# Start-up schedule and priority margins of a planner-ordered 15-product fast matmul with tanh gating

A Trainium2 kernel in Tile, reviewed for correctness before it was run.

## The reference

~~~python
import numpy as np
def setup_inputs():
    batch, m, k, n = 16, 512, 1024, 768
    return {
        "x": np.random.randn(batch, m, k).astype(np.float32),
        "w1": np.random.randn(k, n).astype(np.float32),
        "w2": np.random.randn(k, n).astype(np.float32),
    }
def reference(x: np.ndarray, w1: np.ndarray, w2: np.ndarray) -> np.ndarray:
    y1 = np.matmul(x, w1)
    y2 = np.matmul(x, w2)
    return (np.tanh(y1) * y2).astype(np.float32)
import numpy as _np_drawn
_drawn = setup_inputs
def setup_inputs():
    _np_drawn.random.seed(238801550)
    return _drawn()
~~~

## The kernel before

This version gave wrong values:

~~~text
output 0 (16, 512, 768): relative error 1.016e-01 (under 2e-2 is asked for); farthest at (13, 232, 128): -70.59603881835938 for 71.29731750488281
~~~

~~~python
from contextlib import ExitStack
import concourse.bass as bass
import concourse.tile as tile
from concourse import mybir
from concourse._compat import with_exitstack
from concourse.masks import make_identity
ACT = mybir.ActivationFunctionType
ALU = mybir.AluOpType
A_SUMS = (
    (10, 2, 8, "sub"), (3, 1, 2, "add"), (34, 32, 2, "sub"), (35, 34, 1, "sub"), (11, 3, 8, "sub"),
    (51, 16, 35, "add"), (15, 11, 4, "sub"), (31, 16, 15, "sub"), (63, 31, 32, "add"), (21, 10, 31, "add"),
)
B_SUMS = (
    (48, 32, 16, "sub"), (5, 1, 4, "add"), (36, 32, 4, "sub"), (6, 4, 2, "sub"), (37, 1, 36, "sub"),
    (24, 8, 16, "add"), (45, 37, 8, "sub"), (18, 16, 2, "sub"), (29, 5, 24, "sub"), (27, 29, 6, "sub"),
    (26, 2, 24, "sub"),
)
C_OPS = (
    ("p10", "p", (), "c0", 32, 8, True),
    ("p1", "p", (), "c1", 3, 24, True),
    ("p6", "p", (), "c3", 15, 5, True),
    ("p7", "p", (), "c4", 16, 1, True),
    ("copy376", "copy", ("p7",), "s376", "c4", -1),
    ("add312", "add", ("copy376", "p6"), "c5", "c3", "s376", (1, 1)),
    ("p9", "p", ("add312",), "c5", 31, 37, False),
    ("seed56", "seed", ("p9",), "c6", "c5", 1),
    ("p8", "p", ("seed56",), "c6", 21, 36, False),
    ("copy56", "copy", ("p8",), "s56", "c6", -1),
    ("add64", "add", ("copy376", "p10"), "s64", "c0", "s376", (-1, 1)),
    ("t2", "t", ("add64",), 2, "s64", -1),
    ("p14", "p", ("p9", "seed56"), "c5", 63, 32, False),
    ("th2", "th", ("p14",), 2, "c5", 1),
    ("mh2", "mh", ("p14", "th2"), 2, "c5", 1),
    ("p12", "p", ("add64", "p10"), "c0", 35, 26, False),
    ("copy191", "copy", ("p12",), "s191", "c0", -1),
    ("p11", "p", ("copy191", "p12"), "c0", 34, 18, False),
    ("copy63", "copy", ("p11",), "s63", "c0", -1),
    ("p0", "p", ("copy63", "p11"), "c0", 1, 27, False),
    ("t0", "t", ("p0",), 0, "c0", 1),
    ("add2", "add", ("copy63", "p1"), "c2", "c1", "s63", (1, 1)),
    ("m0", "m", ("add2", "t0"), 0, "c2", 1),
    ("add60", "add", ("copy56", "p0"), "c7", "c0", "s56", (1, -1)),
    ("p4", "p", ("add60",), "c7", 10, 45, False),
    ("copy60", "copy", ("p4",), "s60", "c7", -1),
    ("add8", "add", ("copy60", "p6"), "s8", "c3", "s60", (1, 1)),
    ("t1", "t", ("add8",), 1, "s8", 1),
    ("add128", "add", ("copy191", "p1"), "c10", "c1", "s191", (1, 1)),
    ("p13", "p", ("add128",), "c10", 51, 2, False),
    ("m2", "m", ("p13", "t2"), 2, "c10", 1),
    ("p5", "p", ("add128", "add2", "p1"), "c1", 11, 29, False),
    ("add52", "add", ("add128", "add2", "copy60", "p5"), "c1", "c1", "s60", (1, 1)),
    ("seed16", "seed", ("add52",), "c9", "c1", -1),
    ("p2", "p", ("seed16",), "c9", 4, 6, False),
    ("m1", "m", ("p2", "t1"), 1, "c9", 1),
    ("p3", "p", ("add52", "seed16"), "c1", 8, 48, False),
    ("add4", "add", ("copy56", "p3"), "c8", "c1", "s56", (-1, 1)),
    ("th0", "th", ("add4",), 0, "c8", 1),
    ("mh0", "mh", ("add4", "th0"), 0, "c8", 1),
    ("th1", "th", ("p3",), 1, "c1", 1),
    ("mh1", "mh", ("p3", "th1"), 1, "c1", 1),
)
PE_ORDER = "7 0+ 13+ 6 10 4+ 5+ 9 12 1 14 3+ 2+ 11 8"
FIRST_ORDER = "7 10 1 12 6 11 9 14 8"
LAST_ORDER = "0 13 4 5 3 2"
class Planner:
    LATENCY = {"pe": 0.2, "act": 0.14, "dve": 0.13, "pool": 0.2, "sp": 1.6, "cast": 2.2}
    def __init__(self, n_banks):
        self.ops, self.strict, self.chains = {}, [], {}
        self.bank_free = [(0.0, b) for b in range(n_banks)]
        self.partial = set(range(n_banks))
        self.next = {}
    def op(self, name, engines, due, needs, fn, *args, behind=(), issued=(), chains=(), xfer=0.0, latency=None, seeds=False,
           lands=None):
        assert name not in self.ops, name
        self.ops[name] = dict(engines=engines, due=due, needs=[n for n in needs if n], behind=[n for n in behind if n], issued=[n for n in issued if n], fn=fn, args=args,
                              chains=chains, xfer=xfer, latency=latency, seeds=seeds, lands=lands)
        for c in chains:
            self.chains.setdefault(c, {"left": 0, "bank": None, "end": 0.0})["left"] += 1
    def backward(self, margin):
        users = {n: [] for n in self.ops}
        for n, o in self.ops.items():
            for m in o["needs"]:
                users[m].append(n)
        done, stack = {}, []
        for root in self.ops:
            stack.append((root, False))
            while stack:
                n, ready = stack.pop()
                if n in done:
                    continue
                if not ready:
                    stack.append((n, True))
                    stack.extend((u, False) for u in users[n] if u not in done)
                    continue
                o = self.ops[n]
                due = [1e6 if o["due"] is None else o["due"]]
                if "pe" not in o["engines"]:
                    cost = min(o["engines"].values()) + o["xfer"] + margin.get(n[0], 0.2)
                    due += [done[u] - cost for u in users[n]]
                done[n] = min(due)
        for n, o in self.ops.items():
            o["due"] = done[n]
            for m in o["behind"]:
                users[m].append(n)
            for m in o["issued"]:
                self.next.setdefault(m, []).append(n)
        self.users = users
    def fitting(self, o):
        return [e for e in self.bank_free if not o["seeds"] or e[1] not in self.partial]
    def pick(self, e, options, lag):
        first = min(options)[0]
        s, due, n = min((o for o in options if o[0] <= first + 0.02), key=lambda o: o[1])
        if e in ("pe", "sp"):
            return s, due, n
        until = s + self.ops[n]["engines"][e]
        urgent = [o for o in options if s < o[0] < until and o[1] < due and o[1] + lag < until
                  and due + lag > o[0] + self.ops[o[2]]["engines"][e]]
        return min(urgent, key=lambda o: o[1]) if urgent else (s, due, n)
    def run(self):
        free = {"pe": 0.0, "act": 0.0, "dve": 0.0, "pool": 0.0, "sp": 0.0}
        bandwidth = 1.25
        left = {n: len(o["needs"] + o["behind"] + o["issued"]) for n, o in self.ops.items()}
        ready_at, end, engine_of, start_of = dict.fromkeys(self.ops, 0.0), {}, {}, {}
        ready = {e: [] for e in free}
        def release(n):
            for e in self.ops[n]["engines"]:
                ready[e].append(n)
        for n in self.ops:
            if not left[n]:
                release(n)
        position, lag = 0, 0.0
        strict = set(self.strict)
        while len(end) < len(self.ops):
            best = None
            for e, names in ready.items():
                options = []
                for n in names:
                    if n in strict and n != self.strict[position]:
                        continue
                    o = self.ops[n]
                    s = max(free[e], ready_at[n])
                    new = [c for c in o["chains"] if self.chains[c]["bank"] is None]
                    if new:
                        fit = self.fitting(o)
                        if not fit:
                            continue
                        s = max(s, min(fit)[0])
                    options.append((s, o["due"], n))
                if not options:
                    continue
                s, due, n = self.pick(e, options, lag)
                if best is None or s < best[0]:
                    best = s, e, n
            assert best, ("stuck", [(n, self.ops[n]["needs"]) for n in self.strict[position:position + 3]])
            s, e, n = best
            o = self.ops[n]
            for c in o["chains"]:
                if self.chains[c]["bank"] is None:
                    entry = min(self.fitting(o))
                    self.bank_free.remove(entry)
                    self.chains[c]["bank"] = entry[1]
                    if not o["seeds"]:
                        (self.partial.add if c[0] == "T" else self.partial.discard)(entry[1])
            f = s + o["engines"][e]
            free[e] = f
            if o["lands"]:
                done = o["lands"]
                bandwidth = max(bandwidth, done - 1.6)
            elif o["xfer"]:
                bandwidth = max(bandwidth, f) + o["xfer"]
                done = bandwidth + (o["latency"] or self.LATENCY["cast" if e == "pool" else "sp"])
            else:
                done = f
            end[n], engine_of[n], start_of[n] = done, e, s
            for k in o["engines"]:
                ready[k].remove(n)
            if n in strict:
                position += 1
                lag = s - o["due"]
            for c in o["chains"]:
                chain = self.chains[c]
                chain["end"] = max(chain["end"], done + self.LATENCY[e])
                chain["left"] -= 1
                if not chain["left"]:
                    self.bank_free.append((chain["end"], chain["bank"]))
            for u in self.next.get(n, ()):
                ready_at[u] = max(ready_at[u], f)
                left[u] -= 1
                if not left[u]:
                    release(u)
            for u in self.users[n]:
                same = e in ("act", "dve", "pe") and e in self.ops[u]["engines"]
                slack = 1.0 if n in self.ops[u]["behind"] and self.ops[u]["xfer"] else 0.0
                ready_at[u] = max(ready_at[u], done + slack + (0.06 if same else 0.05 if o["xfer"] or o["lands"] else self.LATENCY[e]))
                left[u] -= 1
                if not left[u]:
                    release(u)
        self.end, self.engine_of, self.start_of = end, engine_of, start_of
        return sorted(self.ops, key=lambda n: start_of[n])
def shared_landings(rings, start, latency):
    now, left, place, landed = start, {}, [0] * len(rings), {}
    while any(p < len(r) for p, r in zip(place, rings)):
        active = [j for j, r in enumerate(rings) if place[j] < len(r) and r[place[j]][1] <= now]
        waiting = [r[place[j]][1] for j, r in enumerate(rings) if place[j] < len(r) and r[place[j]][1] > now]
        if not active:
            now = min(waiting)
            continue
        step = min([left.get(j, rings[j][place[j]][2]) * len(active) for j in active] + [t - now for t in waiting])
        now += step
        for j in active:
            left[j] = left.get(j, rings[j][place[j]][2]) - step / len(active)
            if left[j] < 1e-6:
                landed[rings[j][place[j]][0]] = now + latency[j]
                place[j] += 1
                del left[j]
    return landed
@with_exitstack
def kernel_body(
    ctx: ExitStack,
    tc: tile.TileContext,
    x: bass.AP,
    w1: bass.AP,
    w2: bass.AP,
    out: bass.AP,
):
    nc = tc.nc
    P = 128
    B, M, K = x.shape
    _, N = w1.shape
    KO = K // P
    KH = KO // 2
    MT = B * M // P
    F = 512
    G = N - F
    HEAD = 4
    TRIPLES = (MT - HEAD) // 3
    BY_PE = HEAD + 3
    LOW, HIGH = 512.0, 1024.0
    XT_BUFS, S_BUFS, O_BUFS, C_BUFS = 12, 2, 12, 2
    WARM = 18
    AHEAD = 3
    bf16, f16, f32, i32 = mybir.dt.bfloat16, mybir.dt.float16, mybir.dt.float32, mybir.dt.int32
    xf = x.flatten_outer_dims().rearrange("(mt p) k -> mt p k", p=P)
    of = out.flatten_outer_dims().rearrange("(mt p) n -> mt p n", p=P)
    wr = [w.rearrange("(ko ki) n -> ki ko n", ki=P) for w in (w1, w2)]
    fast = ExitStack()
    flags = ctx.enter_context(tc.tile_pool(name="flags", bufs=1))
    bad = flags.tile([P, 1], i32, name="bad")
    once = fast.enter_context(tc.tile_pool(name="once", bufs=1))
    pspool = fast.enter_context(tc.tile_pool(name="ps", bufs=1, space=bass.MemoryType.PSUM))
    banks = [pspool.tile([P, F], f32, name=f"bank{i}") for i in range(8)]
    n_sums = MT + 2 * KO
    sums = once.tile([P, n_sums], f32, name="sums")
    good = once.tile([P, n_sums], f32, name="good")
    count = once.tile([P, 1], bf16, name="count")
    held = once.tile([P, 1], f32, name="held")
    junk = once.tile([P, K], f16, name="junk")
    ones = once.tile([P, P], f32, name="ones")
    ident = once.tile([P, P], f32, name="ident")
    ident_h = once.tile([P, P], f16, name="ident_h")
    wh = once.tile([P, KO, 2 * N], f16, name="wh")
    wsum = {v: once.tile([P, KH, F], f16, name=f"b{v}") for v, *_ in B_SUMS}
    x0 = once.tile([P, K], f32, name="x0")
    S_NAMES = [o[3] for o in C_OPS if o[1] in ("copy", "add") and o[3][0] == "s"]
    arena = once.tile([P, len(S_NAMES) * C_BUFS * F], f32, name="arena")
    SLOTS = len(S_NAMES) * C_BUFS
    c_bufs = {(s, j): arena[:, (n * C_BUFS + j) * F:(n * C_BUFS + j + 1) * F]
              for n, s in enumerate(S_NAMES) for j in range(C_BUFS)}
    s_bufs = {(v, j): once.tile([P, KH, P], f16, name=f"s{v}_{j}") for v, *_ in A_SUMS for j in range(S_BUFS)}
    o_bufs = [once.tile([P, N], f32, name=f"o{j}") for j in range(O_BUFS)]
    xt_bufs = [once.tile([P, KO, P], f16, name=f"xT{j}") for j in range(XT_BUFS)]
    xt_kept = once.tile([P, KO, P], f16, name="xT_kept")
    xh_bufs = [once.tile([P, K], f16, name=f"xh{j}") for j in range(6)]
    def xh_place(mt):
        if mt < BY_PE:
            return mt - 1
        if mt < 15:
            return (mt - BY_PE) % 3
        return (3, 2, 0, 1)[(mt - 15) % 4]
    def xh_before(mt):
        return next((m for m in range(mt - 1, 0, -1) if xh_place(m) == xh_place(mt)), None)
    pin = tc.keep_in_program_order
    engine = {"dve": nc.vector, "act": nc.scalar, "pool": nc.gpsimd, "sp": nc.sync}
    plan = Planner(8)
    op = plan.op
    def bank(chain):
        return banks[plan.chains[chain]["bank"]]
    BLOCK = {"a": 0, "g": F, "b": 2 * F}
    slices = [("a", k) for k in range(KO)] + [(s, k) for s in "gb" for k in (0, 4, 1, 5, 2, 6, 3, 7)]
    def wf(s, k, n=1):
        j = slices.index((s, k)) % SLOTS
        return arena[:, j * F:(j + n) * F]
    def w_cols(s, k):
        return wh[:, k, BLOCK[s]:BLOCK[s] + F]
    def xh(mt):
        return xh_bufs[xh_place(mt)]
    def xt(mt):
        return xt_kept if mt == HEAD - 1 else xt_bufs[mt % XT_BUFS]
    def half(h):
        return slice(h * KH * P, (h + 1) * KH * P)
    def load_x0(e, h):
        pin(nc.sync.dma_start(x0[:, half(h)], xf[0][:, half(h)]))
    def load_w(e, s, k, t=None):
        if s == "g":
            pin(nc.sync.dma_start(wf(s, k, 2).rearrange("p (h t n) -> p h t n", h=2, t=2)[:, :, t, :],
                                  wr[t].rearrange("p (h q) n -> p h q n", h=2)[:, :, k, F:]))
        elif s == "a":
            pin(nc.sync.dma_start(wf(s, k), wr[0][:, k, :F]))
        else:
            pin(nc.gpsimd.dma_start(w_cols(s, k), wr[1][:, k, :F]))
    def load_x(e, mt, h=None):
        cols = slice(0, K) if h is None else half(h)
        pin(nc.gpsimd.dma_start(xh(mt)[:, cols], xf[mt][:, cols]))
    def copy(e, dst, src):
        if e == "act":
            pin(nc.scalar.copy(dst, src))
        else:
            pin(engine[e].tensor_copy(dst, src))
    def cast_w(e, s, k):
        copy(e, w_cols(s, k), wf(s, k))
    def t_bank(mt, chain):
        b = bank(chain)
        return b if mt == 0 else b.bitcast(f16)[:, :F]
    def transpose_pe(e, mt, h, chain):
        src, one = (x0, ident) if mt == 0 else (xh(mt), ident_h)
        for k in range(KH):
            pin(nc.tensor.transpose(t_bank(mt, chain)[:, k * P:(k + 1) * P],
                                    src[:, (h * KH + k) * P:(h * KH + k + 1) * P], one))
    def evacuate(e, mt, h, chain):
        copy(e, xt(mt)[:, h * KH:(h + 1) * KH, :].rearrange("p k m -> p (k m)"), t_bank(mt, chain))
    def transpose(e, mt):
        pin(nc.sync.dma_start_transpose(xt(mt), xh(mt)))
    def abs_sum(e, src, column, scale=1.0):
        pin(nc.scalar.activation(junk[:, :src.shape[-1]], src, ACT.Abs, scale=scale,
                                 accum_out=sums[:, column:column + 1]))
    def abs_x(e, mt):
        abs_sum(e, xh(mt) if mt else x0, mt)
    def abs_w(e, t, k):
        abs_sum(e, wh[:, k, t * N:(t + 1) * N], MT + t * KO + k, K / N)
    def w_block(v, ks):
        if v in wsum:
            return wsum[v][:, ks, :]
        bit = v.bit_length() - 1
        lo = BLOCK["abg"[bit % 3]]
        return wh[:, bit // 3 * KH + ks.start:bit // 3 * KH + ks.stop, lo:lo + F]
    def w_rhs(v, k):
        return w_block(v, slice(k, k + 1))[:, 0, :]
    OP = {"add": ALU.add, "sub": ALU.subtract}
    def w_sum(e, v, a, b, how, ks):
        pin(engine[e].tensor_tensor(w_block(v, ks), w_block(a, ks), w_block(b, ks), OP[how]))
    def x_operand(i, v):
        if v & (v - 1):
            return s_bufs[v, i % S_BUFS]
        bit = v.bit_length() - 1
        return xt(HEAD + 3 * i + bit // 2)[:, bit % 2 * KH:(bit % 2 + 1) * KH, :]
    def x_sum(e, i, v, a, b, how):
        pin(engine[e].tensor_tensor(x_operand(i, v), x_operand(i, a), x_operand(i, b), OP[how]))
    def out_tile(mt):
        return o_bufs[mt % O_BUFS]
    def store(e, mt, lo=0, n=N):
        pin(nc.sync.dma_start(of[mt][:, lo:lo + n], out_tile(mt)[:, lo:lo + n]))
    def mm(e, chain, mt, k, rhs, first):
        pin(nc.tensor.matmul(bank(chain), xt(mt)[:, k, :], rhs, start=first, stop=k == KO - 1, skip_group_check=True))
    def plain_tanh(e, mt, lo, n, chain, at):
        pin(nc.scalar.activation(out_tile(mt)[:, lo:lo + n], bank(chain)[:, at:at + n], ACT.Tanh))
    def plain_mul(e, mt, lo, n, chain, at):
        o = out_tile(mt)[:, lo:lo + n]
        pin(nc.vector.tensor_tensor(o, o, bank(chain)[:, at:at + n], ALU.mult))
    def place(i, name):
        if name[0] == "c":
            return bank((i, name))
        return c_bufs[name, i % C_BUFS]
    def product(e, i, dst, a, b, begins):
        for k in range(KH):
            pin(nc.tensor.matmul(place(i, dst), x_operand(i, a)[:, k, :], w_rhs(b, k),
                                 start=begins and k == 0, stop=k == KH - 1, skip_group_check=True))
    def c_copy(e, i, dst, src, sign):
        pin(nc.scalar.activation(place(i, dst), place(i, src), ACT.Copy, scale=float(sign)))
    def c_add(e, i, dst, src, other, signs):
        a, b = place(i, src), place(i, other)
        if signs == (-1, 1):
            a, b = b, a
        pin(nc.vector.tensor_tensor(place(i, dst), a, b, ALU.add if signs == (1, 1) else ALU.subtract))
    def c_tanh(e, i, r, src, lo, n, sign):
        pin(nc.scalar.activation(out_tile(HEAD + 3 * i + r)[:, lo:lo + n], place(i, src)[:, :n], ACT.Tanh,
                                 scale=float(sign)))
    def c_mul(e, i, r, src, lo, n, at):
        o = out_tile(HEAD + 3 * i + r)[:, lo:lo + n]
        pin(nc.vector.tensor_tensor(o, o, place(i, src)[:, at:at + n], ALU.mult))
    def flag_1(e):
        pin(nc.vector.tensor_scalar(good, sums, HIGH, None, ALU.is_le))
    def flag_2(e):
        pin(nc.vector.scalar_tensor_tensor(good, sums, LOW, good, ALU.is_ge, ALU.mult))
    def flag_3(e):
        with nc.allow_low_precision(reason="whole numbers under 256"):
            pin(nc.vector.tensor_reduce(count, good, mybir.AxisListType.X, ALU.add))
    def flag_4(e):
        pin(nc.tensor.matmul(bank("flag")[:, :8], ones.bitcast(bf16)[:, 1:2 * P:2], count.to_broadcast([P, 8]), start=True, stop=True))
    def flag_5(e):
        pin(nc.vector.tensor_scalar(bad, bank("flag")[:, :1], float(P * n_sums) * 2.0 ** -12, None, ALU.not_equal))
    def gate(e, s, k):
        pin(nc.gpsimd.tensor_copy(held, w_cols(s, k)[:, :1]))
    MM = 0.2158
    SLOT = KH * MM
    CAST = {"a": {"dve": 0.37}, "g": {"act": 0.495}}
    START = 27.6
    ORIGIN = START - 6 * SLOT
    position = {}
    for n, entry in enumerate(PE_ORDER.split()):
        for i in range(TRIPLES):
            position["p" + entry.rstrip("+"), i] = (i + (entry[-1] == "+")) * 15 + n
    for n, p in enumerate(FIRST_ORDER.split()):
        position["p" + p, 0] = 6 + n
    for n, p in enumerate(LAST_ORDER.split()):
        position["p" + p, TRIPLES - 1] = TRIPLES * 15 + n
    sequence = sorted((z, i, p) for (p, i), z in position.items())
    slot_of = {(i, p): ORIGIN + z * SLOT for z, i, p in sequence}
    plan.strict = [f"{p}.{i}" for _, i, p in sequence]
    XW, XX = 0.655, 1.4
    on_sp = ["x00"] + [f"a{k}" for k in range(KO)] + [f"g{k}{t}" for k in range(KH) for t in range(2)]
    on_sp.insert(4, "x01")
    on_pool = [f"x{mt}{h}" for h in range(2) for mt in (1, 2, 3)]
    late = [f"b{k}" for s, k in slices if s == "b"]
    rows_in = (HEAD + 2, HEAD, HEAD + 1)
    GATE = ("g", 1)
    rings = [[(n, 0.75, 0.655) for n in on_sp],
             [(n, 1.5 + 0.6 * j, 0.68) for j, n in enumerate(on_pool)] + [(n, 17.5 + 0.6 * j, 0.68) for j, n in enumerate(late)] +
             [(f"x{mt}", 22.5 + 0.6 * j, XX) for j, mt in enumerate(rows_in)]]
    lands = shared_landings(rings, 0.75, (2.1, 2.6))
    for n, what in enumerate(on_sp):
        before = [f"L{on_sp[n - 1]}"] if n else []
        if what[0] == "x":
            op(f"L{what}", {"sp": 0.05}, 0.1 * n - 100, [], load_x0, int(what[2]), issued=before, lands=lands[what])
        else:
            s, k = what[0], int(what[1])
            j = slices.index((s, k))
            old = [slices[i - SLOTS] for i in range(j, j + 1 + (s == "g")) if i >= SLOTS]
            op(f"L{what}", {"sp": 0.05}, 0.1 * n - 100, [], load_w, s, k, int(what[2]) if s == "g" else None, issued=before,
               behind=[f"c{a}{b}" for a, b in old], lands=lands[what])
    for n, what in enumerate(on_pool):
        op(f"L{what}", {"pool": 0.58}, 0.1 * n - 100, [], load_x, int(what[1]), int(what[2]),
           issued=[f"L{on_pool[n - 1]}"] if n else [], lands=lands[what])
    op("gate", {"pool": 0.1}, 0.0, ["c%s%d" % GATE], gate, *GATE)
    for n, what in enumerate(late):
        op(f"c{what}", {"pool": 0.58}, 0.1 * n, [], load_w, "b", int(what[1]), issued=[f"c{late[n - 1]}" if n else "gate"], lands=lands[what])
    for n, mt in enumerate(rows_in):
        op(f"L{mt}", {"pool": 0.58}, 1 + 0.1 * n, [], load_x, mt, issued=[f"L{rows_in[n - 1]}" if n else f"c{late[-1]}"], lands=lands[f"x{mt}"])
    landed = {}
    for s, k in slices:
        loads = [f"g{k % KH}{t}" for t in range(2)] if s == "g" else [f"{s}{k}"]
        landed[s, k] = max(lands[n] for n in loads)
        if s != "b":
            op(f"c{s}{k}", CAST[s], landed[s, k] + 0.3, [f"L{n}" for n in loads], cast_w, s, k)
    all_casts = [f"c{s}{k}" for s, k in slices if s != "b"]
    for t in range(2):
        for k in range(KO):
            op(f"aw{t}{k}", {"act": 0.81}, START + 26 + 8 * (t * KO + k), [f"cg{k}", f"c{'ab'[t]}{k}"], abs_w, t, k)
    def by_pe(mt, h, due, load):
        fp32 = mt == 0
        op(f"PT{mt}{h}", {"pe": 0.44 if fp32 else 0.24}, due, [load], transpose_pe, mt, h, ("T", mt, h), chains=[("T", mt, h)])
        op(f"e{mt}{h}", {"dve": 0.6 if fp32 else 0.45, "act": 0.5}, due + 0.4, [f"PT{mt}{h}"], evacuate, mt, h, ("T", mt, h),
           chains=[("T", mt, h)])
    for mt in range(HEAD):
        for h in range(2):
            by_pe(mt, h, lands[f"x{mt}{h}"] - 2, f"Lx{mt}{h}")
        op(f"D{mt}", {"act": 1.05}, START + 20 + 2 * mt, [f"Lx{mt}0", f"Lx{mt}1"], abs_x, mt)
    for mt in rows_in:
        for h in range(2):
            by_pe(mt, h, lands[f"x{mt}"] - 2, f"L{mt}")
    def made(mt):
        return [f"e{mt}0", f"e{mt}1"] if mt < BY_PE else [f"T{mt}"]
    xt_readers = {mt: [] for mt in range(MT)}
    def plain(mt, s, due, behind=()):
        for n, k in enumerate([k for u, k in slices if u == s]):
            before = list(behind) + ([f"m{mt}{s}0"] if n else [])
            op(f"m{mt}{s}{k}", {"pe": MM}, due(n), [f"c{s}{k}", f"e{mt}{k // KH}"], mm, (s, mt), mt, k, w_cols(s, k), n == 0,
               behind=before, chains=[(s, mt)])
        last = [f"m{mt}{s}{k}" for k in range(KO)]
        xt_readers[mt] += last
        return last
    outs = {mt: [] for mt in range(MT)}
    def reuse_out(mt):
        return [f"st{mt - O_BUFS}"] if mt >= O_BUFS else []
    def finals(mt, s, due, last):
        if s != "b":
            lo, n = (0, F) if s == "a" else (F, G)
            op(f"th{s}{mt}", {"act": 0.5 if n == F else 0.28}, due, last, plain_tanh, mt, lo, n, (s, mt), 0,
               behind=reuse_out(mt), chains=[(s, mt)])
        if s != "a":
            lo, n, at = (0, F, 0) if s == "b" else (F, G, G)
            op(f"mu{s}{mt}", {"dve": 0.6 if n == F else 0.33}, due, last + [f"th{'a' if s == 'b' else s}{mt}"], plain_mul, mt, lo, n,
               (s, mt), at, chains=[(s, mt)])
            outs[mt].append(f"mu{s}{mt}")
    for n, s in enumerate("agb"):
        for mt in range(HEAD):
            if (s, mt) == ("g", HEAD - 1):
                due, behind = (lambda n: 1e4 + n), [f"p0.{TRIPLES - 1}"]
            else:
                due, behind = (lambda n: landed[slices["agb".index(s) * KO + n]] + 0.8 + 0.02 * mt), []
            finals(mt, s, due(KO - 1) + (5.0, 3.0, 4.0)[n], plain(mt, s, due, behind))
    c_ops = {o[0]: o for o in C_OPS}
    readers = {}
    for o in C_OPS:
        for operand in ((o[4],) if o[1] in ("t", "m", "th", "mh") else o[4:6] if o[1] == "add" else ()):
            if operand[0] == "s":
                readers.setdefault(operand, []).append(o[0])
    a_readers = {v: [] for v, *_ in A_SUMS}
    for o in C_OPS:
        if o[1] == "p" and o[4] in a_readers:
            a_readers[o[4]].append(o[0])
    for v, a, b, _ in A_SUMS:
        for u in (a, b):
            if u in a_readers:
                a_readers[u].append(f"S{v}")
    pieces = [slice(0, 2), slice(2, 4)]
    def w_needs(v, q):
        if v in wsum:
            return [f"B{v}.{q}"]
        bit = v.bit_length() - 1
        return [f"c{s}{k}" for s in "abg"[bit % 3] for k in range(bit // 3 * KH + pieces[q].start, bit // 3 * KH + pieces[q].stop)]
    for v, a, b, how in B_SUMS:
        for q, ks in enumerate(pieces):
            op(f"B{v}.{q}", {"dve": 0.6}, None, w_needs(a, q) + w_needs(b, q), w_sum, v, a, b, how, ks)
    def x_needs(i, v):
        if v & (v - 1):
            return [f"S{v}.{i}"]
        bit = v.bit_length() - 1
        mt = HEAD + 3 * i + bit // 2
        return [f"e{mt}{bit % 2}"] if mt < BY_PE else [f"T{mt}"]
    LAST = 2.0
    TIME = {"t": 0.5, "m": 0.6, "th": 0.28, "mh": 0.33, "add": 0.6, "copy": 0.5, "seed": 0.5, "p": SLOT}
    soonest, until = {}, {}
    for i in range(TRIPLES):
        for name, kind, needs, *_ in C_OPS:
            soonest[i, name] = max([until[i, n] for n in needs] + ([slot_of[i, name]] if kind == "p" else []))
            until[i, name] = soonest[i, name] + TIME[kind] + 0.2
        for v, a, b, how in A_SUMS:
            op(f"S{v}.{i}", {"dve": 0.335}, None, x_needs(i, a) + x_needs(i, b), x_sum, i, v, a, b, how,
               behind=[f"{r}.{i - S_BUFS}" for r in a_readers[v]] if i >= S_BUFS else [])
            for u in (a, b):
                if not u & (u - 1):
                    xt_readers[HEAD + 3 * i + (u.bit_length() - 1) // 2].append(f"S{v}.{i}")
        for o in C_OPS:
            name, kind, needs = o[:3]
            needs = [f"{n}.{i}" for n in needs]
            chains = sorted({(i, p) for p in o[3:6] if isinstance(p, str) and p[0] == "c"})
            if kind == "p":
                needs += x_needs(i, o[4]) + w_needs(o[5], 0) + w_needs(o[5], 1)
                op(f"{name}.{i}", {"pe": SLOT}, slot_of[i, name], needs, product, i, *o[3:], chains=chains)
                if not o[4] & (o[4] - 1):
                    xt_readers[HEAD + 3 * i + (o[4].bit_length() - 1) // 2].append(f"{name}.{i}")
                continue
            if kind in ("seed", "copy", "add"):
                before = []
                if o[3][0] == "s":
                    before = [f"{r}.{i - C_BUFS}" for r in readers[o[3]]] if i >= C_BUFS else all_casts
                if kind == "add":
                    op(f"{name}.{i}", {"dve": 0.6}, None, needs, c_add, i, *o[3:], behind=before, chains=chains, seeds=True)
                else:
                    op(f"{name}.{i}", {"act": 0.495}, None, needs, c_copy, i, *o[3:], behind=before, chains=chains, seeds=True)
                continue
            r = o[3]
            mt = HEAD + 3 * i + r
            due = soonest[i, name] + LAST
            if kind in ("t", "th"):
                lo, n = (0, F) if kind == "t" else (F, G)
                op(f"{name}.{i}", {"act": 0.5 if n == F else 0.285}, due, needs, c_tanh, i, r, o[4], lo, n, o[5],
                   behind=reuse_out(mt), chains=chains)
            else:
                lo, n, at = (0, F, 0) if kind == "m" else (F, G, G)
                op(f"{name}.{i}", {"dve": 0.6 if n == F else 0.335}, due + 1, needs, c_mul, i, r, o[4], lo, n, at, chains=chains)
                outs[mt].append(f"{name}.{i}")
    for mt in range(MT):
        i = (mt - HEAD) // 3 if mt >= HEAD else -1
        if mt == HEAD - 1:
            op(f"st{mt}", {"sp": 0.05}, 60, ["mub3"], store, mt, 0, F, behind=["p0.2"], xfer=0.7)
            op(f"st{mt}M", {"sp": 0.05}, 2e4, ["mug3"], store, mt, F, G, xfer=0.4)
            continue
        late = [f"p0.{i + 1}"] if i < TRIPLES - 1 else []
        if i < 0:
            late = [f"p{(12, 14, 0, 0)[mt]}.1"]
        op(f"st{mt}", {"sp": 0.05}, slot_of[max(i, 0), "p2"] + 12, outs[mt], store, mt, behind=late, xfer=1.0)
    for mt in range(BY_PE, MT):
        back = xh_before(mt)
        free = [] if back is None else ([f"PT{back}0", f"PT{back}1"] if back < BY_PE else [f"T{back}"]) + [f"D{back}"]
        op(f"L{mt}", {"pool": 0.58}, None, [], load_x, mt,
           issued=[f"L{mt - 1}" if mt > BY_PE else f"L{rows_in[-1]}"] + ([f"T{mt - AHEAD}"] if mt - AHEAD >= BY_PE else []),
           behind=free, xfer=XX)
        op(f"T{mt}", {"sp": 0.05}, None, [f"L{mt}"], transpose, mt, issued=[f"T{mt - 1}"] if mt > BY_PE else [],
           behind=xt_readers[mt - XT_BUFS] if mt >= XT_BUFS and mt - XT_BUFS != HEAD - 1 else [], xfer=1.2, latency=3.0)
    for mt in range(HEAD, MT):
        op(f"D{mt}", {"act": 1.05}, START - 9 + 4.33 * (mt - HEAD) if mt >= BY_PE + 3 else START + 8 + 1.5 * (mt - BY_PE) if mt >= BY_PE else START + 14 + 2 * mt, [f"L{mt}"], abs_x, mt)
    op("f1", {"dve": 0.3}, None, [], flag_1, behind=[f"D{mt}" for mt in range(MT)] + [f"aw{t}{k}" for t in range(2) for k in range(KO)])
    op("f2", {"dve": 0.2}, None, ["f1"], flag_2)
    op("f3", {"dve": 0.2}, None, ["f2"], flag_3)
    op("f4", {"pe": 0.1}, ORIGIN, [], flag_4, behind=["f3"], chains=["flag"])
    op("f5", {"dve": 0.2}, ORIGIN + 15 * SLOT * TRIPLES - 10, ["f4"], flag_5, chains=["flag"])
    plan.backward({"S": 3.0, "T": 4.0, "L": 6.0, "B": 2.0})
    order = plan.run()
    soon = {"L" + n for n in on_pool[:3]} | {"L" + n for n in on_sp[:4]}
    pin(nc.vector.memset(ones, 2.0 ** -12))
    for n in range(WARM):
        pin(nc.tensor.matmul(banks[n % 8][:, n // 8 % 2 * 2 * P:][:, :2 * P], ones.bitcast(bf16)[:, :P], ones.bitcast(bf16), start=True, stop=True))
    for n in sorted(soon, key=lambda n: plan.start_of[n]):
        o = plan.ops[n]
        o["fn"](plan.engine_of[n], *o["args"])
    make_identity(nc, ident)
    pin(nc.vector.tensor_copy(ident_h, ident))
    for n in order:
        if n not in soon:
            o = plan.ops[n]
            o["fn"](plan.engine_of[n], *o["args"])
    fast.close()
    flag = nc.values_load(bad[:1, :1], min_val=0, max_val=1)
    with tc.If(flag > 0, preferred_fallthrough_block=False):
        general_path(tc, xf, wr, of, N, F)
def general_path(tc, xf, wr, of, N, F):
    nc = tc.nc
    P = 128
    MT, _, K = xf.shape
    KO = K // P
    G = N - F
    f16, f32, i32 = mybir.dt.float16, mybir.dt.float32, mybir.dt.int32
    with ExitStack() as stack:
        pool = lambda name, bufs, **k: stack.enter_context(tc.tile_pool(name=name, bufs=bufs, **k))
        once = pool("general", 1)
        work = pool("general_work", 2)
        ps = pool("general_ps", 2, space=bass.MemoryType.PSUM)
        def powers(total, n, tag):
            p = work.tile([P, n], f32, name=tag)
            nc.vector.tensor_scalar(p.bitcast(i32), total.bitcast(i32), 0x7F800000, None, ALU.bitwise_and)
            nc.vector.tensor_scalar(p, p, 2.0 ** -100, 2.0 ** 100, ALU.max, ALU.min)
            r = work.tile([P, n], f32, name=tag + "r")
            nc.vector.reciprocal(r, p)
            return p, r
        ones = once.tile([P, P], f32, name="g_ones")
        nc.vector.memset(ones, 2.0 ** -12)
        asum = once.tile([P, 2, KO], f32, name="g_asum")
        junk = once.tile([P, K], f16, name="g_junk")
        wf = [once.tile([P, KO, N], f32, name=f"g_wf{t}") for t in range(2)]
        wh = [once.tile([P, KO, N], f16, name=f"g_wh{t}") for t in range(2)]
        w_p = once.tile([P, 2], f32, name="g_wp")
        for t in range(2):
            nc.sync.dma_start(wf[t], wr[t])
            for k in range(KO):
                nc.scalar.activation(junk[:, :N], wf[t][:, k, :], ACT.Abs, accum_out=asum[:, t, k:k + 1])
            part = work.tile([P, 1], f32, name="g_part")
            nc.vector.tensor_reduce(part, asum[:, t, :], mybir.AxisListType.X, ALU.add)
            total = ps.tile([P, F], f32, name="g_total")
            nc.tensor.matmul(total[:, :1], ones, part, start=True, stop=True)
            p, r = powers(total[:, :1], 1, "g_w")
            nc.vector.tensor_copy(w_p[:, t:t + 1], p)
            for k in range(KO):
                nc.vector.tensor_scalar(wh[t][:, k, :], wf[t][:, k, :], r, None, ALU.mult)
        with tc.For_i(0, MT, 1) as i:
            xt32 = work.tile([P, K], f32, name="g_x")
            nc.sync.dma_start(xt32, xf[i])
            s = work.tile([P, 1], f32, name="g_s")
            nc.scalar.activation(junk, xt32, ACT.Abs, scale=2.0 ** -12, accum_out=s)
            p, r = powers(s, 1, "g_xp")
            xh = work.tile([P, K], f16, name="g_xh")
            nc.vector.tensor_scalar(xh, xt32, r, None, ALU.mult)
            xt = work.tile([P, KO, P], f16, name="g_xt")
            nc.sync.dma_start_transpose(xt, xh)
            scale = work.tile([P, 2], f32, name="g_scale")
            nc.vector.tensor_scalar(scale, w_p, p, None, ALU.mult)
            o = work.tile([P, N], f32, name="g_o")
            for lo, n in ((0, F), (F, G)):
                y = [ps.tile([P, F], f32, name=f"g_y{t}") for t in range(2)]
                for t in range(2):
                    for k in range(KO):
                        nc.tensor.matmul(y[t][:, :n], xt[:, k, :], wh[t][:, k, lo:lo + n],
                                         start=k == 0, stop=k == KO - 1)
                nc.scalar.activation(o[:, lo:lo + n], y[0][:, :n], ACT.Tanh, scale=scale[:, :1])
                nc.vector.scalar_tensor_tensor(o[:, lo:lo + n], y[1][:, :n], scale[:, 1:2], o[:, lo:lo + n],
                                               ALU.mult, ALU.mult)
            nc.sync.dma_start(of[i], o)
_INS = ['x', 'w1', 'w2']
_OUTS = [((16, 512, 768), 'float32')]
def kernel(**inputs):
    import numpy as _np
    import concourse.bacc as _bacc
    import concourse.tile as _tile
    from concourse import mybir as _mybir
    from concourse.bass_utils import run_bass_kernel_spmd as _run
    nc = _bacc.Bacc("TRN2", target_bir_lowering=False, num_devices=1)
    arrays, args = {}, []
    for name in _INS:
        a = _np.ascontiguousarray(inputs[name])
        if a.dtype.kind in "iu":
            a = a.astype(_np.int64)
        arrays[f"in_{name}_dram"] = a
        args.append(nc.dram_tensor(f"in_{name}_dram", a.shape, _mybir.dt.from_np(a.dtype), kind="ExternalInput").ap())
    for i, (shape, dtype) in enumerate(_OUTS):
        dt = _mybir.dt.from_np(_np.dtype(dtype))
        args.append(nc.dram_tensor(f"out_{i}_dram", shape, dt, kind="ExternalOutput").ap())
    with _tile.TileContext(nc) as tc:
        kernel_body(tc, *args)
    r = _run(nc, [arrays], core_ids=[0])
    got = tuple(r.results[0][f"out_{i}_dram"] for i in range(len(_OUTS)))
    return got[0]
~~~

## The change

The kernel computes tanh(x·w1)·(x·w2) with a 15-product scheme per three row tiles. A Python planner simulates the engines, assigns the eight PSUM banks and fixes program order. This change tunes the start: the gate for the w2 loads waits on an earlier cast, and those loads are planned 1.3 µs sooner. Rows 4 to 6 are evacuated by ScalarE only, and the slack margins for the operand sums S and B shrink so that these sums compete less with urgent VectorE work.

~~~diff
--- before.py
+++ after.py
@@ -421,11 +421,11 @@
     on_sp.insert(4, "x01")
     on_pool = [f"x{mt}{h}" for h in range(2) for mt in (1, 2, 3)]
     late = [f"b{k}" for s, k in slices if s == "b"]
     rows_in = (HEAD + 2, HEAD, HEAD + 1)
-    GATE = ("g", 1)
+    GATE = ("g", 0)
     rings = [[(n, 0.75, 0.655) for n in on_sp],
-             [(n, 1.5 + 0.6 * j, 0.68) for j, n in enumerate(on_pool)] + [(n, 17.5 + 0.6 * j, 0.68) for j, n in enumerate(late)] +
+             [(n, 1.5 + 0.6 * j, 0.68) for j, n in enumerate(on_pool)] + [(n, 16.2 + 0.6 * j, 0.68) for j, n in enumerate(late)] +
              [(f"x{mt}", 22.5 + 0.6 * j, XX) for j, mt in enumerate(rows_in)]]
     lands = shared_landings(rings, 0.75, (2.1, 2.6))
     for n, what in enumerate(on_sp):
         before = [f"L{on_sp[n - 1]}"] if n else []
@@ -457,9 +457,9 @@
             op(f"aw{t}{k}", {"act": 0.81}, START + 26 + 8 * (t * KO + k), [f"cg{k}", f"c{'ab'[t]}{k}"], abs_w, t, k)
     def by_pe(mt, h, due, load):
         fp32 = mt == 0
         op(f"PT{mt}{h}", {"pe": 0.44 if fp32 else 0.24}, due, [load], transpose_pe, mt, h, ("T", mt, h), chains=[("T", mt, h)])
-        op(f"e{mt}{h}", {"dve": 0.6 if fp32 else 0.45, "act": 0.5}, due + 0.4, [f"PT{mt}{h}"], evacuate, mt, h, ("T", mt, h),
+        op(f"e{mt}{h}", {"dve": 0.6 if fp32 else 0.45, "act": 0.5} if mt < HEAD else {"act": 0.5}, due + 0.4, [f"PT{mt}{h}"], evacuate, mt, h, ("T", mt, h),
            chains=[("T", mt, h)])
     for mt in range(HEAD):
         for h in range(2):
             by_pe(mt, h, lands[f"x{mt}{h}"] - 2, f"Lx{mt}{h}")
@@ -594,9 +594,9 @@
     op("f2", {"dve": 0.2}, None, ["f1"], flag_2)
     op("f3", {"dve": 0.2}, None, ["f2"], flag_3)
     op("f4", {"pe": 0.1}, ORIGIN, [], flag_4, behind=["f3"], chains=["flag"])
     op("f5", {"dve": 0.2}, ORIGIN + 15 * SLOT * TRIPLES - 10, ["f4"], flag_5, chains=["flag"])
-    plan.backward({"S": 3.0, "T": 4.0, "L": 6.0, "B": 2.0})
+    plan.backward({"S": 1.5, "T": 4.0, "L": 6.0, "B": 0.5})
     order = plan.run()
     soon = {"L" + n for n in on_pool[:3]} | {"L" + n for n in on_sp[:4]}
     pin(nc.vector.memset(ones, 2.0 ** -12))
     for n in range(WARM):
~~~

## The check

The check is the build for the chip, then a run in the instruction-level simulator with its race detector on. The run must end, and the outputs must be finite and agree with the reference within bounds. The ways it can end:

A. it passes
B. a data race: two accesses to the same memory (SBUF, PSUM or DRAM) that nothing orders, a PSUM bank conflict among them
C. a semaphore race: a wait that different increments can meet, or an increment or clear that is not ordered with a wait and can change what the wait sees
D. deadlock or hang: instructions wait on each other for ever, whether the build finds the cycle, the simulator stops, or the run times out
E. NaN or inf turns up in an output or on the way
F. wrong values: finite, but they differ from the reference by more than the check allows
G. a read of memory that was never written or still holds another tile's data, or an access out of bounds
H. the build refuses the kernel: no space, an operand or instruction that the hardware rules do not allow, or a check of the builder such as low-precision accumulation
I. the chip stops the program with an error

## The review, before the run

**Where the previous error comes from.** Element (13, 232, 128) is row 6888, so tile 53: triple 16, r = 1, columns 0–511. That is `m1`, which reads c9. c9 is `seed16` (ScalarE writes −c1), then `p2` with `begins` False. The seed equals A4·B4 + A8·B16, variance 1024, the same as a correct y2. Losing it in one block out of 96 gives sqrt(1/96) ≈ 0.102, against 0.1016 reported. The largest deviation of 142 is about 4.4 sigma of 32, as expected for a single 128×512 block.

**Why a seed is lost.** The Trainium skill's "PSUM — Partial Sum Buffer" says a starting matmul clears the written bits of the whole 2 KiB bank and sets only the columns it writes. It adds that engine writes never change the bits, and that a non-starting matmul overwrites where the bit is clear. The planner models this with `partial`, but updates it by `(self.partial.add if c[0] == "T" else self.partial.discard)(entry[1])`. The chain `"flag"` begins with "f", so its bank is marked full. Yet `flag_4` writes only `bank("flag")[:, :8]` with `start=True`. A seeded chain that takes this bank next loses columns 8–511. 504/512 of one block gives 0.101.

**Does the change move the flag away from seeds?** The faulty line is untouched, so only the schedule can help. Times are in µs, first from the start of triple 16, ignoring common lag.
- `T59` waits for `p2.14`, `L63` waits for `T59`, and x tile 63 lands near 11.1.
- `D63` runs at about 11.2–12.2 on an idle ScalarE.
- f1 to f3 have due 1e6 and fit VectorE gaps at about 12.6, 14.2 and 14.45. `f4` enters PE after `p13.16`, about 2.6 into triple 17.
- `f5` runs after `add64.17`, and the bank is free near 5.6 into triple 17.
- Banks are reused oldest first. c5.17 has already opened. `seed56.17` (7.2) takes the bank freed by `m2.16` (3.9). `seed16.16` (7.7) takes the flag bank. `p1.17`, which would have been harmless, opens at 7.87.

This hand trace lands on c9 of triple 16, the observed place.

**Effect of each edit on that window.**
- Gate, `b` loads and ACT-only evacuation act only in the first tens of microseconds. PE order is strict, and loads and transposes are later paced by their readers. VectorE is about 85% loaded and DMA about 83%, so start-up differences should drain well before triple 16.
- The S margin moves S11's due time from 8.24 to 11.87 in its period. `add52` (8.0) and `add8` (8.08) win in both cases. The other sums are far from their due times, so the VectorE order appears unchanged.
- Stores still precede transposes on SP.
- A uniform shift of PE leaves the choices unchanged, because `lag` enters both sides.

To become safe, `f5` must free the bank after about 6.5, so that `p1.17` takes it. An earlier release gives the bank to `seed56.17`, which is also harmful.

**Checked and found safe.**
- Gate: it reads `w_cols("g", 0)`, written by the ScalarE cast. The planner orders it after `cg0`, whose loads are on SP, so there is no cycle.
- Arena: 14 slots; g3 and g7 reuse slots 0 and 1 behind the casts of a0 and a1.
- `evacuate` on ScalarE copies the same f16 PSUM view to the same destination.
- Warm-up: all banks start in `partial`, which covers the half-bank warm matmuls.
- The T chains are marked partial correctly.
- The fallback: `bad` tests only absolute sums, so a lost seed does not trigger `general_path`.
- Slots and shapes are unchanged from a version that ran to the comparison.

**Least trusted place:** the `partial` update for the `"flag"` chain, and the seeded chain that inherits its bank.

Chances: A 15%, B 2%, C 1%, D 2%, E 1%, F 77%, G 1%, H 1%, I 0%.
Forecast: F.

## The result

The version gave wrong values.

~~~text
output 0 (16, 512, 768): relative error 1.016e-01 (under 2e-2 is asked for); farthest at (13, 232, 128): -70.59603881835938 for 71.29731750488281
~~~

## The repair

A later version passed the same check. Against the failing version:

~~~diff
--- before.py
+++ after.py
@@ -70,10 +70,10 @@
         self.partial = set(range(n_banks))
         self.next = {}
     def op(self, name, engines, due, needs, fn, *args, behind=(), issued=(), chains=(), xfer=0.0, latency=None, seeds=False,
-           lands=None):
+           lands=None, hold=0.0):
         assert name not in self.ops, name
         self.ops[name] = dict(engines=engines, due=due, needs=[n for n in needs if n], behind=[n for n in behind if n], issued=[n for n in issued if n], fn=fn, args=args,
-                              chains=chains, xfer=xfer, latency=latency, seeds=seeds, lands=lands)
+                              chains=chains, xfer=xfer, latency=latency, seeds=seeds, lands=lands, hold=hold)
         for c in chains:
             self.chains.setdefault(c, {"left": 0, "bank": None, "end": 0.0})["left"] += 1
     def backward(self, margin):
@@ -120,7 +120,7 @@
         free = {"pe": 0.0, "act": 0.0, "dve": 0.0, "pool": 0.0, "sp": 0.0}
         bandwidth = 1.25
         left = {n: len(o["needs"] + o["behind"] + o["issued"]) for n, o in self.ops.items()}
-        ready_at, end, engine_of, start_of = dict.fromkeys(self.ops, 0.0), {}, {}, {}
+        ready_at, end, engine_of, start_of = {n: o["hold"] for n, o in self.ops.items()}, {}, {}, {}
         ready = {e: [] for e in free}
         def release(n):
             for e in self.ops[n]["engines"]:
@@ -160,7 +160,7 @@
                     self.bank_free.remove(entry)
                     self.chains[c]["bank"] = entry[1]
                     if not o["seeds"]:
-                        (self.partial.add if c[0] == "T" else self.partial.discard)(entry[1])
+                        (self.partial.add if c[0] in ("T", "f") else self.partial.discard)(entry[1])
             f = s + o["engines"][e]
             free[e] = f
             if o["lands"]:
@@ -274,9 +274,7 @@
     def xh_place(mt):
         if mt < BY_PE:
             return mt - 1
-        if mt < 15:
-            return (mt - BY_PE) % 3
-        return (3, 2, 0, 1)[(mt - 15) % 4]
+        return (mt - BY_PE) % 6
     def xh_before(mt):
         return next((m for m in range(mt - 1, 0, -1) if xh_place(m) == xh_place(mt)), None)
     pin = tc.keep_in_program_order
@@ -454,7 +452,8 @@
     all_casts = [f"c{s}{k}" for s, k in slices if s != "b"]
     for t in range(2):
         for k in range(KO):
-            op(f"aw{t}{k}", {"act": 0.81}, START + 26 + 8 * (t * KO + k), [f"cg{k}", f"c{'ab'[t]}{k}"], abs_w, t, k)
+            late = START + 32 + 8 * (t * KO + k)
+            op(f"aw{t}{k}", {"act": 0.81}, late + 6, [f"cg{k}", f"c{'ab'[t]}{k}"], abs_w, t, k, hold=late)
     def by_pe(mt, h, due, load):
         fp32 = mt == 0
         op(f"PT{mt}{h}", {"pe": 0.44 if fp32 else 0.24}, due, [load], transpose_pe, mt, h, ("T", mt, h), chains=[("T", mt, h)])
@@ -463,7 +462,7 @@
     for mt in range(HEAD):
         for h in range(2):
             by_pe(mt, h, lands[f"x{mt}{h}"] - 2, f"Lx{mt}{h}")
-        op(f"D{mt}", {"act": 1.05}, START + 20 + 2 * mt, [f"Lx{mt}0", f"Lx{mt}1"], abs_x, mt)
+        op(f"D{mt}", {"act": 1.05}, START + 8, [f"Lx{mt}0", f"Lx{mt}1"], abs_x, mt, hold=11 + 4 * mt)
     for mt in rows_in:
         for h in range(2):
             by_pe(mt, h, lands[f"x{mt}"] - 2, f"L{mt}")
@@ -589,7 +588,9 @@
         op(f"T{mt}", {"sp": 0.05}, None, [f"L{mt}"], transpose, mt, issued=[f"T{mt - 1}"] if mt > BY_PE else [],
            behind=xt_readers[mt - XT_BUFS] if mt >= XT_BUFS and mt - XT_BUFS != HEAD - 1 else [], xfer=1.2, latency=3.0)
     for mt in range(HEAD, MT):
-        op(f"D{mt}", {"act": 1.05}, START - 9 + 4.33 * (mt - HEAD) if mt >= BY_PE + 3 else START + 8 + 1.5 * (mt - BY_PE) if mt >= BY_PE else START + 14 + 2 * mt, [f"L{mt}"], abs_x, mt)
+        i, r = divmod(mt - HEAD, 3)
+        soon = START + 3 + 1.1 * r if i == 0 else slot_of[i, "p7"] - 8 + 4.3 * r
+        op(f"D{mt}", {"act": 1.05}, soon + 4, [f"L{mt}"], abs_x, mt, hold=soon)
     op("f1", {"dve": 0.3}, None, [], flag_1, behind=[f"D{mt}" for mt in range(MT)] + [f"aw{t}{k}" for t in range(2) for k in range(KO)])
     op("f2", {"dve": 0.2}, None, ["f1"], flag_2)
     op("f3", {"dve": 0.2}, None, ["f2"], flag_3)
~~~

## Which parts matter

Each of these was run through the same check:

- only the part of the repair at lines 73 to 76 (from `lands=None):`) of the failing version: gave wrong values, as before
- only the part of the repair at lines 163 to 163 (from `(self.partial.add if c[0] == "T" else self.partial.discard)(entry[1])`) of the failing version: passed the check
- only the part of the repair at lines 277 to 279 (from `if mt < 15:`) of the failing version: gave wrong values ("output 0 (16, 512, 768): relative error 3.443e-01 (under 2e-2 is asked for); farthest at (14, 121, 565): 318.63555908203125 for -76.32966613769531")

## Why

**The fault.** The planner gives PSUM banks to chains and keeps a set `partial`: banks whose last user left written bits clear in some columns. A chain whose first operation has `seeds=True` must not take such a bank: `return [e for e in self.bank_free if not o["seeds"] or e[1] not in self.partial]`. The set is kept up to date by `(self.partial.add if c[0] == "T" else self.partial.discard)(entry[1])`. Only transpose chains are added. The chain `"flag"` begins with "f", so its bank counts as fully written.

It is not. `flag_4` is a matmul with `start=True` into `bank("flag")[:, :8]`. By the PSUM rules this clears the written bits of the whole bank and sets those of columns 0–7 only. Columns 8–511 stay clear.

**How the message comes about.**
- Element (13, 232, 128) is row 13·512 + 232 = 6888, so tile 53. 53 − 4 = 49 = 3·16 + 1: triple 16, r = 1. Column 128 is in the first 512, so `m1` reads c9.
- c9 is seeded by `("seed16", "seed", ("add52",), "c9", "c1", -1)` on ScalarE, which does not set the bits. `p2` follows with `begins` False, so its first matmul adds in columns 0–7 and overwrites in columns 8–511. Its later matmuls add to that, and the seed is lost in 504 columns.
- The lost seed is, up to sign, A4·B4 + A8·B16. Each product sums 512 terms, so the variance of the seed is about 1024, the same as that of y2. The output holds 64 tiles of 1.5 such blocks, 96 in all. sqrt((504/512)/96) ≈ 0.101, against 1.016e-01 reported.
- `p2` sets the bits of all 512 columns again, so one block is spoilt and no more.

The change edits the gate, load times, the engine of some evacuations and two margins. None touches this update. The error figure and the worst element are the same before and after, which fits an unmoved inheritor of the flag bank.

**The repair.** `if c[0] in ("T", "f")` alone passed the check. No other chain key starts with "f": the rest start with "T", "a", "g", "b" or an integer. The flag bank is now withheld from seeded chains until an unseeded chain other than a transpose has taken it, which discards the bank from the set. This cures the cause wherever `f4` falls in the schedule.

The other parts are not needed for this check:
- Lines 73–76 alone, which only add `hold` with default 0.0, gave the same wrong values.
- The new `xh_place` alone gave 3.443e-01 at (14, 121, 565). Row 7289 is tile 56, and 52 = 3·17 + 1: triple 17, r = 1, columns read from c1. That fits a moved schedule in which another seeded chain inherits the flag bank, one whose loss spreads further through c1. The later version has this `xh_place` together with the corrected line and passes.
- The `hold` uses in `aw` and `D` are scheduling changes, not run alone.

**Not settled.** The planner's bank table is not printed, so c9 of triple 16 as inheritor rests on the location and size of the error. Which chain was hit in the `xh_place` run is open too.

## On a chip

Yes, it would do harm: bank assignment and matmul order are fixed at build, and the Trainium skill's "PSUM — Partial Sum Buffer" says a starting matmul clears the whole bank's bits on trn2 and that ScalarE writes never set them, so the seed would be overwritten with no error raised. The kernel's own fallback would not notice, since `bad` tests only the absolute sums of the inputs. This rests on that page and the code; no chip run is shown.

## The review in hindsight

The review was right in letter and cause. Two steps decided it. It turned the earlier error message into a place and a size: tile 53, c9, one block, "504/512 of one block gives 0.101". It then compared `partial` with what each chain really writes, and found that `"flag"` writes 8 columns but is discarded as full. Having seen that the change leaves this line alone, it asked whether the edits move the flag bank away from seeded chains through the schedule, and judged that they most likely do not; the identical message fits that.

The weak part is the hand trace of times, such as "`seed16.16` (7.7) takes the flag bank. `p1.17`, which would have been harmless, opens at 7.87". These margins of tenths of a microsecond carry more precision than a hand trace supports, and no planner output confirms them. The sign of the seed is also dropped: `seed16` writes the negative of A4·B4 + A8·B16. Neither affects the conclusion.

## What to carry to other kernels

When software tracks which PSUM banks may be seeded by ScalarE or VectorE, check every matmul with `start=True` that writes less than a full bank, small helper matmuls included: on the partition quadrants it writes, it clears the bits of the whole bank and sets only those of its own columns. When a wrong-value fault survives a scheduling change with the same element and the same error, look for a rule the schedule relies on, not for a timing. Such a fault can move or grow when another part of the schedule is touched, as the `xh_place` run suggests, so correct the rule.
